# A change to a kernel

A Trainium2 kernel in Tile. Each change is traced through the code before it is run; then its result is given, and at the end why.

## The inputs

From the reference program:

~~~python
D_MODEL = 1024
BATCH = 1
SEQ = 256
DEPTH = 2
HEAD_DIM = 64
RWKV_HEADS = (D_MODEL // 2) // HEAD_DIM
FOX_HEADS = (D_MODEL // 2) // HEAD_DIM
RWKV_WIDTH = RWKV_HEADS * HEAD_DIM
FOX_WIDTH = FOX_HEADS * HEAD_DIM
MIX_WIDTH = RWKV_WIDTH + FOX_WIDTH
DECAY_LORA = int(max(32, round(1.8 * RWKV_WIDTH ** 0.5 / 32) * 32))
AAA_LORA = int(max(32, round(1.8 * RWKV_WIDTH ** 0.5 / 32) * 32))
GATE_LORA = int(max(32, round(0.6 * RWKV_WIDTH ** 0.8 / 32) * 32))
RWKV_COLS = 3 * RWKV_WIDTH + DECAY_LORA + AAA_LORA + GATE_LORA
FOX_COLS = 3 * FOX_WIDTH + FOX_HEADS
IN_COLS = RWKV_COLS + FOX_COLS
FOX_BLOCK = 128
CONV_WIDTH = 31
D_FF = 2816
N_EXPERTS = 8
TOP_K = 2
D_FF_EXPERT = 3584
LN_EPS = 1e-5
GN_EPS = 64e-5
DEEPNORM_ALPHA = (2.0 * DEPTH) ** 0.25
DEEPNORM_BETA = (8.0 * DEPTH) ** -0.25
N_EVEN = (DEPTH + 1) // 2
N_ODD = DEPTH // 2
kernel_name = "hybrid_rwkv7_fox_conformer_moe_deepnorm"
~~~

The reference program's inputs, by name, type and shape:

~~~text
x: float32 [1, 256, 1024]
mix_w_in: float32 [1, 1024, 3240]
rwkv_mu: float32 [1, 1696]
rwkv_w0: float32 [1, 512]
rwkv_w_up: float32 [1, 32, 512]
rwkv_a0: float32 [1, 512]
rwkv_a_up: float32 [1, 32, 512]
rwkv_g_up: float32 [1, 96, 512]
rwkv_k_k: float32 [1, 8, 64]
rwkv_k_a: float32 [1, 8, 64]
rwkv_r_k: float32 [1, 8, 64]
rwkv_gn_g: float32 [1, 8, 64]
rwkv_gn_b: float32 [1, 8, 64]
fox_b_f: float32 [1, 8]
mix_w_out: float32 [1, 1024, 1024]
mix_ln_g: float32 [1, 1024]
mix_ln_b: float32 [1, 1024]
ffn_w_gate: float32 [1, 1024, 2816]
ffn_w_up: float32 [1, 1024, 2816]
ffn_w_down: float32 [1, 2816, 1024]
ffn_ln_g: float32 [1, 1024]
ffn_ln_b: float32 [1, 1024]
conv_w_pw1: float32 [1, 1024, 2048]
conv_b_pw1: float32 [1, 2048]
conv_w_dw: float32 [1, 31, 1024]
conv_b_dw: float32 [1, 1024]
conv_ln_g: float32 [1, 1024]
conv_ln_b: float32 [1, 1024]
conv_w_pw2: float32 [1, 1024, 1024]
conv_b_pw2: float32 [1, 1024]
conv_post_ln_g: float32 [1, 1024]
conv_post_ln_b: float32 [1, 1024]
moe_w_router: float32 [1, 1024, 8]
moe_w_gate: float32 [1, 8, 1024, 3584]
moe_w_up: float32 [1, 8, 1024, 3584]
moe_w_down: float32 [1, 8, 3584, 1024]
moe_ln_g: float32 [1, 1024]
moe_ln_b: float32 [1, 1024]
~~~

## The kernel

This version passes the check below. Parts that the changes do not touch are left out, as marked.

~~~python
import math
from contextlib import ExitStack
import numpy as np
import concourse.bass as bass
import concourse.bacc as bacc
import concourse.tile as tile
from concourse import mybir
F32 = mybir.dt.float32
F32R = mybir.dt.float32r
BF16 = mybir.dt.bfloat16
I32 = mybir.dt.int32
AF = mybir.ActivationFunctionType
ALU = mybir.AluOpType
AX = mybir.AxisListType
P = 128
T = 256
D = 1024
NK = D // P
FF = 2816
NE = 8
FE = 3584
CW = 31
NQ = (6, 6, 6, 6, 6, 6, 7, 7)
NV = tuple(max(CW - 4 * q, 0) for q in NQ)
ALPHA = math.sqrt(2.0)
LN_EPS = 1e-5
GN_EPS = 64e-5
NEG = -1.0e30
_PAR = {}
def _par_cols():
    n = 0
    for name, w in (
        ("mu_r", 4), ("mu_k", 4), ("mu_v", 4), ("mu_a", 1), ("mu_b", 1), ("a0", 4), ("k_k", 4), ("k_a", 4),
        ("r_k", 4), ("gn_g", 4), ("gn_b", 4), ("b_f", 1), ("ln1_g", 8), ("ln1_b", 8), ("ln2_g", 8),
        ("ln2_b", 8), ("b_pw1", 16), ("b_dw", 8), ("cln_g", 8), ("cln_b", 8), ("pln_g", 8), ("pln_b", 8),
        ("w_dw", 4 * sum(NQ)), ("w_dv", sum(NV)),
    ):
        _PAR[name] = (n, w)
        n += w
    return n
NPAR = _par_cols()
_CST, _CST0 = {}, {}
def _cst_cols(d, *cols):
    n = 0
    for name, w in cols:
        d[name] = (n, w)
        n += w
    return n
NCST = _cst_cols(_CST, ("ident", 128), ("iota", 128), ("ustr", 256), ("lt8", 64), ("id32", 32), ("s8", 8))
# ... lines 50 to 53 left out
    def put(name, a):
        d, t = (_CST, c) if name in _CST else (_CST0, c0)
        o, w = d[name]
        t[:, o : o + w] = a
# ... lines 58 to 85 left out
class Trunk:
    def __init__(self, ctx, tc, a, out, dbg=None):
        self.ctx, self.tc, self.nc, self.a, self.out = ctx, tc, tc.nc, a, out
        self.dbg_out = dbg or {}
        self.n, self.turn = 0, {"a": 0, "b": 0, "h": 0}
        self.pin, self.pins = None, []
    def dbg(self, name, ap):
        if name in self.dbg_out:
            self.nc.sync.dma_start(self.dbg_out[name], ap)
    def par(self, name, j=0, rows=slice(0, P)):
        o, w = _PAR[name]
        return self.parT[rows, o + j : o + j + 1]
    def cst(self, name, rows=slice(0, P)):
        d, t = (_CST, self.cstT) if name in _CST else (_CST0, self.cst0T)
        o, w = d[name]
        return t[rows, o : o + w]
    def halves(self, tag):
        self.n += 1
        pool = self.ap if tag == "x" else self.mp
        return [pool.tile([P, NK, T], F32R, tag=tag + q, name=f"{tag}{q}_{self.n}") for q in "hl"]
    def tok(self):
        self.n += 1
        return self.tp.tile([P, 2, D], F32, tag="tok", bufs=2, name=f"tok_{self.n}")
    def row(self, i, pool=None):
        self.n += 1
        t = (pool or self.rp).tile([P, D], F32, tag="row", bufs=3 if pool is None else 1, name=f"row_{self.n}")
        self.nc.gpsimd.dma_start(t, self.a["rows"][i : i + 1].to_broadcast([P, D]))
        return t
    def psum(self, name, tag="b"):
        i = self.turn[tag]
        self.turn[tag] = (i + 1) % 4
        return self.qsum(name, {"a": "ggff", "b": "rrry"}[tag][i])
    def tmp(self, pool, shape, tag, bufs=2, dtype=F32):
        self.n += 1
        return pool.tile(shape, dtype, tag=tag, bufs=bufs, name=f"{tag}_{self.n}")
    def wload(self, *srcs, pool=None):
        self.n += 1
        w = (pool or self.wp).tile([P, 2048], F32, tag="w", name=f"w_{self.n}")
        for view, src in srcs:
            self.nc.sync.dma_start(view(w), src)
        return w
    def wsplit(self, w):
        nc = self.nc
        nk, c = w.shape[1:]
        g = nk // (-(-nk * c // 1024))
        parts = []
        for k in range(0, nk, g):
            wh, wl = [t[:, : g * c].rearrange("p (k c) -> p k c", k=g) for t in self.hpair()]
            pa, pv = self.pins.pop(0) if self.pins else (None, None)
            with self.behind(pa):
                self.split_act = nc.scalar.activation(wh, w[:, k : k + g], AF.Copy)
            with self.behind(pv):
                self.split_ins = nc.vector.tensor_tensor(wl, w[:, k : k + g], wh.bitcast(F32), op=ALU.subtract)
            parts.append((wh, wl))
        return lambda k: (parts[k // g][0][:, k % g], parts[k // g][1][:, k % g])
    def behind(self, pin):
        return self.tc.issue_after(pin.ins) if pin is not None else ExitStack()
    def hpair(self):
        self.turn["h"] += 1
        return self.hring[(self.turn["h"] - 1) % self.nring]
    def hpairs(self, pool, *ids):
        return [[pool.tile([P, 1024], F32R, name=f"w{q}{i}") for q in "hl"] for i in ids]
    def wcols(self, dram, c0, ncols, k0=0, nk=NK):
        v = lambda w: w[:, : nk * ncols].rearrange("p (k c) -> p k c", k=nk)
        w = self.wload((v, dram[k0 * P : (k0 + nk) * P, c0 : c0 + ncols].rearrange("(k p) c -> p k c", p=P)))
        return v(w)
    def rsqrt(self, dst, src, eps=0.0):
# ... lines 153 to 157 left out
        y = self.sm.tile(shape, F32, tag=f"rsy{shape[-1]}", bufs=1, name=f"rsy_{self.n}")
# ... lines 159 to 164 left out
    def exp_ln_table(self):
        self.nc.scalar.preload_act_table_set("natural_log_exp_and_others")
    def split_psum(self, hi, lo, src, scale=None):
        nc = self.nc
        nc.scalar.activation(hi, src, AF.Copy)
        nc.vector.tensor_tensor(lo, src, hi.bitcast(F32), op=ALU.subtract)
    def gemm_cm(self, outs, w, xh, xl):
        nc = self.nc
        for k in range(NK):
            wh, wl = w(k)
            for ps, c0, n, first in outs:
                cols = slice(c0, c0 + n)
                nc.tensor.matmul(ps, wh[:, cols], xh[:, k], start=first and k == 0, stop=False, skip_group_check=True)
                nc.tensor.matmul(ps, wh[:, cols], xl[:, k], start=False, stop=False, skip_group_check=True)
                nc.tensor.matmul(ps, wl[:, cols], xh[:, k], start=False, stop=k == NK - 1, skip_group_check=True)
    def setup(self):
        nc, ctx, tc = self.nc, self.ctx, self.tc
        self.cp = ctx.enter_context(tc.tile_pool(name="cp", bufs=1))
        self.wp = ctx.enter_context(tc.tile_pool(name="wp", bufs=4, side="right"))
        self.hring = self.hpairs(ctx.enter_context(tc.tile_pool(name="hr", bufs=1, side="right")), *range(4))
        self.nring = 3
        self.t1 = ctx.enter_context(ExitStack())
        self.mp = self.t1.enter_context(tc.tile_pool(name="mp", bufs=1, side="right"))
        self.sm = ctx.enter_context(tc.tile_pool(name="sm", bufs=2))
        self.ap = ctx.enter_context(tc.tile_pool(name="ap", bufs=1))
        self.parT = self.cp.tile([P, NPAR], F32, name="parT")
        self.wrT = self.cp.tile([P, NK, 32], F32, name="wrT")
        self.aI = [self.cp.tile([P, P], F32R, name="aI" + q) for q in "hl"]
        self.cstT = self.cp.tile([P, NCST], F32, name="cstT")
    def layer0_mix(self):
        nc, tc, a = self.nc, self.tc, self.a
        ctx = ExitStack()
        self.l0 = l0 = ctx.enter_context(tc.tile_pool(name="l0", bufs=1))
        self.psx = self.ctx.enter_context(ExitStack())
        self.ps = self.psx.enter_context(tc.tile_pool(name="pq", bufs=1, space=bass.MemoryType.PSUM))
        fl = lambda ap: ap.rearrange("p k t -> p (k t)")
        xT = self.wp.tile([P, 2048], F32, tag="w", name="xT")
        wl = self.wp.tile([P, 2048], F32, tag="w", name="wlora")[:, : NK * 168]
# ... lines 203 to 206 left out
        wup = l0.tile([33, 512], F32, name="wup")
        nc.gpsimd.dma_start(wup, a["wup"])
        agup = l0.tile([P, 512], F32, name="agup")
        nc.gpsimd.dma_start(agup, a["agup"])
        nc.gpsimd.dma_start(self.cstT, a["cst"])
        self.cst0T = l0.tile([P, NCST0], F32, name="cst0T")
        nc.gpsimd.dma_start(self.cst0T, a["cst0"])
        xh, xl = self.halves("x")
        wv = wl.rearrange("p (k c) -> p k c", k=NK)
        wlo = []
        for q in range(2):
# ... lines 218 to 222 left out
        omu = l0.tile([P, 14], F32, name="omu")
# ... lines 224 to 226 left out
        def shift(dst, ps, i, rows=slice(0, P)):
            nc.scalar.activation(dst, ps, AF.Copy, scale=omu[rows, i : i + 1])
            nc.vector.scalar_tensor_tensor(dst[:, 1:T], ps[:, 0 : T - 1], muc(i, rows), dst[:, 1:T],
                                           op0=ALU.mult, op1=ALU.add)
# ... lines 231 to 243 left out
        self.sg = sg = l0.tile([P, T], F32, name="sg")
        nc.scalar.activation(sg[64:128], la[64:128], AF.Sigmoid)
        nc.scalar.activation(sg[0:32], lb[0:32], AF.Sigmoid)
        self.lw = lw = l0.tile([P, 2, 512], F32, name="lw")
# ... lines 248 to 251 left out
        self.aT = aT = l0.tile([P, 4, T], F32, name="aT")
# ... lines 253 to 290 left out
    def out_begin(self):
        self.oacc = [[self.qsum("acc", t) for t in ts] for ts in (("g", "g"), ("f", "f"))]
    def add_rows(self, acc, xh, xl):
        nc = self.nc
        ah, al = self.aI
        for tb in range(2):
            ts = slice(tb * P, (tb + 1) * P)
            for k in range(NK):
                o = acc[tb][k // 4][:, (k % 4) * P : (k % 4 + 1) * P]
                nc.tensor.matmul(o, xh[:, k, ts], ah, start=False, stop=False, skip_group_check=True)
                nc.tensor.matmul(o, xh[:, k, ts], al, start=False, stop=False, skip_group_check=True)
                nc.tensor.matmul(o, xl[:, k, ts], ah, start=False, stop=False, skip_group_check=True)
    def out_rows(self, g):
        return self.wrows(self.a["w_out"], 2 * g), self.mixh, self.mixl, 2 * g
    def out_part(self, g, first=False):
        self.gemm_tok_part(self.oacc, *self.out_rows(g), first)
    def qsum(self, name, tag="r"):
        self.n += 1
        return self.ps.tile([P, 512], F32, tag=tag, name=f"{name}_{self.n}", bufs={"g": 2, "r": 3, "y": 1, "f": 2}[tag])
    def pair(self, tag, bufs=1):
        return self.tmp(self.l0, [P, 2, T], tag, bufs)
    def par2(self, name, G):
        o, w = _PAR[name]
        return self.parT[:, o + 2 * G : o + 2 * G + 2].unsqueeze(2).to_broadcast([P, 2, T])
    def rwkv_in(self, G, xh, xl, shift):
        nc = self.nc
        q = {"G": G}
        for i, nm in enumerate(("r", "k", "v")):
            w = self.wsplit(self.wcols(self.a["w_in"], 512 * i + 2 * G * P, 2 * P))
            q[nm] = self.pair(nm, 2)
            ps = self.qsum("rkv", "g")
            self.gemm_cm([(ps[:, b * T : (b + 1) * T], b * P, P, b == 0) for b in range(2)], w, xh, xl)
            for b in range(2):
                shift(q[nm][:, b], ps[:, b * T : (b + 1) * T], 4 * i + 2 * G + b)
        return q
    def rwkv_prep(self, q):
# ... lines 327 to 371 left out
        for b in range(2):
            pt = self.qsum("tok", "f")
            for n, src in enumerate((v[:, b, 0:P], v[:, b, P:T], kt[:, b, 0:P], bt[:, b, 0:P])):
                nc.tensor.transpose(pt[:, n * P : (n + 1) * P], src, ident)
            nc.scalar.activation(tok[:, b].rearrange("p i c -> p (i c)"), pt, AF.Copy)
# ... lines 377 to 382 left out
    def rwkv_scores(self, q):
# ... lines 384 to 386 left out
        for b in range(2):
            for c in range(2):
                cs = slice(c * P, (c + 1) * P)
                sT = self.tmp(self.l0, [P, 2, 4, P], "sT", 5)
                for h in range(2):
                    hs = slice(64 * h, 64 * h + 64)
                    ps = self.qsum("sc")
                    for n, lh in enumerate((bt, kt)):
                        nc.tensor.matmul(ps[:, n * T : (n + 1) * T], lh[hs, b, cs],
                                         kr[hs, b, c].rearrange("p i t -> p (i t)"), start=n == 0, stop=n == 1,
# ... lines 397 to 399 left out
    def rwkv_inverse(self, q):
        nc = self.nc
        NI = 8
# ... lines 403 to 412 left out
        X = v3(self.tmp(self.l0, [P, T], "X", 1))
        Y = v3(self.tmp(self.l0, [P, T], "Y", 1))
        def level(l):
            bm = self.tmp(self.l0, sh, "bm", 2)
            nc.vector.tensor_tensor(bm, bd, lvl[:, l].unsqueeze(1).to_broadcast(sh), op=ALU.mult)
            return bm
# ... lines 419 to 541 left out
    def fox_decay(self, zf):
# ... lines 543 to 553 left out
        lf = l0.tile([P, 16], F32, name="lf")
# ... lines 555 to 559 left out
        self.ncb = ncb = l0.tile([72, T], BF16, name="ncb")
# ... lines 561 to 567 left out
        self.idb = l0.tile([P, P], BF16, name="idb")
        self.mkb = l0.tile([P, P], BF16, name="mkb")
        self.s8 = l0.tile([72, 8], BF16, name="s8")
# ... lines 571 to 577 left out
    def fox_values(self, xh, xl):
        nc, l0, w_in = self.nc, self.l0, self.a["w_in"]
        self.vt = vt = l0.tile([P, 2, 512], F32, name="vt")
        pv = [self.qsum("fv", "g") for _ in range(2)]
        for kk in range(2):
            wv = self.wsplit(self.wcols(w_in, 2720, 512, 4 * kk, 4))
            for k in range(4):
                wh, wl = wv(k)
                for tb in range(2):
# ... lines 587 to 589 left out
                    nc.tensor.matmul(pv[tb], xh[:, kx, ts], wl, start=False, stop=False)
                    nc.tensor.matmul(pv[tb], xl[:, kx, ts], wh, start=False, stop=kx == NK - 1)
        nc.scalar.activation(vt[:, 0], pv[0], AF.Copy)
        nc.vector.tensor_copy(vt[:, 1], pv[1])
    def fox_qk(self, G, xh, xl):
        nc = self.nc
        qk = []
        for i, c0 in enumerate((1696, 2208)):
            w = self.wsplit(self.wcols(self.a["w_in"], c0 + 2 * G * P, 2 * P))
            ps = self.qsum("fqk", "g")
            self.gemm_cm([(ps[:, b * T : (b + 1) * T], b * P, P, b == 0) for b in range(2)], w, xh, xl)
            t = self.pair(f"fq{i}")
            nc.scalar.activation(t.rearrange("p b t -> p (b t)"), ps, AF.Copy, scale=1.0 if i else 0.125)
            qk.append(t)
        return qk
# ... lines 605 to 642 left out
    def gemm_tok(self, acc, dram, sh, sl, fin):
        for g in range(2):
            self.gemm_tok_part(acc, self.wrows(dram, 2 * g), sh, sl, 2 * g)
        self.gemm_tok_end(acc, [(self.wrows(dram, 2 * g), sh, sl, 2 * g) for g in (2, 3)], fin, True)
    def wrows(self, dram, k0):
        v = lambda w: w.rearrange("p (k c) -> p k c", k=2)
        return v(self.wload((v, dram[k0 * P : (k0 + 2) * P].rearrange("(k p) c -> p k c", p=P))))
    def tok_products(self, acc, ws, sh, sl, k0, k, tb, hfs, start=False):
        nc = self.nc
        wh, wl = ws(k)
        ts = slice(tb * P, (tb + 1) * P)
        mm = lambda hf, l, r, st: nc.tensor.matmul(acc[tb][hf], l[:, k0 + k, ts], r[:, 512 * hf : 512 * hf + 512],
                                                   start=st, stop=False, skip_group_check=True)
        for hf in hfs:
            mm(hf, sh, wh, start)
            mm(hf, sh, wl, False)
        for hf in hfs:
            mm(hf, sl, wh, False)
    def gemm_tok_part(self, acc, w, sh, sl, k0, first=False):
        ws = self.wsplit(w)
        for k in range(2):
            for tb in range(2):
                self.tok_products(acc, ws, sh, sl, k0, k, tb, (0, 1), first and k == 0)
    def gemm_tok_end(self, acc, parts, fin, early=False):
        ws = {}
        order = [(0, 0, 0, 0), (0, 0, 1, 0), (0, 1, 0, 0), (1, 0, 0, 1), (1, 0, 1, 1), (1, 1, 0, 1), (1, 1, 1, 1)]
        order.insert(5 if early else 3, (0, 1, 1, 0))
        for n, tb, hf, done in order:
            w, sh, sl, k0 = parts[n]
            if n not in ws:
                ws[n] = self.wsplit(w)
            for k in range(2):
                self.tok_products(acc, ws[n], sh, sl, k0, k, tb, (hf,))
            if done and fin:
                fin(tb, hf, acc[tb][hf])
# ... lines 678 to 691 left out
    def stats(self, z, st, hf):
        self.nc.vector.bn_stats(st[:, hf], z[:, 512 * hf : 512 * hf + 512])
    def moments(self, st):
        mv = self.tmp(self.sm, [P, 2], "bmv")
        self.nc.vector.bn_aggr(mv, st.rearrange("p a b -> p (a b)"))
        return mv
# ... lines 698 to 702 left out
        def fin(tb, hf, ps):
            zh = z[:, tb, 512 * hf : 512 * hf + 512]
            if res is not None:
                nc.vector.tensor_tensor(zh, zh, ps, op=ALU.add)
                ps = zh
            src[tb][hf] = ps
            nc.vector.bn_stats(st[tb][:, hf], ps)
            if hf == 1:
                rs, nm = self.rstd(self.moments(st[tb]))
                for q in range(2):
                    self.pin_act = nc.scalar.activation(z[:, tb, 512 * q : 512 * q + 512], src[tb][q], AF.Identity, scale=rs, bias=nm)
        return z, fin
    def transposed(self, z, take):
        nc = self.nc
        ps = [self.psum("tr") for _ in range(4)]
        v = lambda k: ps[k // 2][:, (k % 2) * T : (k % 2 + 1) * T]
        for tb in range(2):
            for k in range(NK):
                nc.tensor.transpose(v(k)[:, tb * P : (tb + 1) * P], z[:, tb, k * P : (k + 1) * P], self.cst("ident"))
        for k in range(NK):
            take(k, v(k))
    def norm_halves(self, z, nm):
        nc = self.nc
        xh, xl = self.halves("x")
        def take(k, ps):
            g, b = self.par(nm + "_g", k), self.par(nm + "_b", k)
            ta = nc.scalar.activation(xh[:, k], ps, AF.Identity, scale=g, bias=b)
            t = self.tmp(self.sm, [P, T], "nt")
            nc.vector.tensor_scalar(t, ps, g, b, op0=ALU.mult, op1=ALU.add)
            takes.append((ta, nc.vector.tensor_tensor(xl[:, k], t, xh[:, k].bitcast(F32), op=ALU.subtract)))
# ... lines 733 to 735 left out
        return xh, xl
    def rows_scaled(self, gi, extra=None):
        nc = self.nc
        g, b = self.row(gi), self.row(gi + 1)
        nc.gpsimd.tensor_scalar(g, g, ALPHA, None, op0=ALU.mult)
        nc.gpsimd.tensor_scalar(b, b, ALPHA, None, op0=ALU.mult)
        if extra is not None:
            nc.gpsimd.tensor_tensor(b, b, self.row(extra), op=ALU.add)
        return g, b
    def residual(self, z, rows):
        nc = self.nc
        g, b = rows
        for tb in range(2):
            nc.vector.tensor_tensor(z[:, tb], z[:, tb], g, op=ALU.mult)
            nc.vector.tensor_tensor(z[:, tb], z[:, tb], b, op=ALU.add)
    def out_norm(self):
        self.nring = 4
        self.tp = self.ctx.enter_context(self.tc.tile_pool(name="tp", bufs=1))
        self.rpx = self.ctx.enter_context(ExitStack())
        self.rp = self.rpx.enter_context(self.tc.tile_pool(name="rp", bufs=1))
        self.nc.gpsimd.dma_start(self.wrT, self.a["w_r"])
        self.xtok, fin = self.norm()
        for tb in range(2):
            for hf in range(2):
                fin(tb, hf, self.oacc[tb][hf])
        return self.norm_halves(self.xtok, "ln1")
    def ffn(self, xh, xl):
# ... lines 763 to 766 left out
        with tc.tile_pool(name="fp", bufs=2) as fp:
            nch = FF // T
            prev, ends = None, []
            for c in range(nch + 1):
                if c < nch:
                    ps = [self.psum("gu") for _ in range(2)]
                    for q, nm in enumerate(("wg1", "wu1")):
                        w = self.wsplit(self.wcols(a[nm], c * T, T))
                        self.gemm_cm([(ps[i][:, q * T : (q + 1) * T], i * P, P, q == 0) for i in range(2)], w, xh, xl)
                    hh = self.tmp(fp, [P, 2, T], "hh", 2, F32R)
                    hl = self.tmp(fp, [P, 2, T], "hl", 2, F32R)
                    for i in range(2):
                        s = self.tmp(fp, [P, T], "silu")
                        nc.scalar.activation(s, ps[i][:, :T], AF.Silu)
                        last = nc.vector.tensor_tensor(s, s, ps[i][:, T:], op=ALU.mult)
                        nc.scalar.activation(hh[:, i], s, AF.Copy)
                        nc.vector.tensor_tensor(hl[:, i], s, hh[:, i].bitcast(F32), op=ALU.subtract)
                if c > 0:
                    prev = (self.wrows(a["wd1"], 2 * (c - 1)), *prev, 0)
                    if c < nch - 1:
                        self.gemm_tok_part(acc, *prev, c == 1)
                    else:
                        ends.append(prev)
                prev = (hh, hl)
                if c == 1:
                    with tc.issue_after(last.ins):
# ... lines 793 to 797 left out
    def conv(self, xh, xl):
# ... lines 799 to 801 left out
        cp = ctx.enter_context(tc.tile_pool(name="cvp", bufs=1))
        cv = cp.tile([P, NK, T], F32, name="cv")
        ones = cp.tile([P, P], F32, name="ones")
        with self.behind(self.pin):
            nc.vector.memset(ones, 1.0)
        hs = [cp.tile([P, 4, T + 4 * (max(NQ) - 1)], F32, name=f"h4_{n}") for n in range(2)]
# ... lines 808 to 813 left out
        gl = [cp.tile([P, mv + T], F32, name=f"glu_{n}") for n in range(2)]
# ... lines 815 to 820 left out
        NS = 6
        bp = cp.tile([1, D], F32, name="bp")
        nc.gpsimd.dma_start(bp, a["rows"][4:5])
        b2 = cp.tile([1, P + 2 * D], F32R, name="b2")
# ... lines 825 to 829 left out
        mc = self.tmp(cp, [P, 2, T], "mc", 1)
        for i in range(NK):
            w = self.wload(
                (lambda w: w.rearrange("p (k c) -> p k c", k=NK)[:, :, 0:P],
                 a["w_pw1"][:, i * P : (i + 1) * P].rearrange("(k p) c -> p k c", p=P)),
                (lambda w: w.rearrange("p (k c) -> p k c", k=NK)[:, :, P:],
                 a["w_pw1"][:, D + i * P : D + (i + 1) * P].rearrange("(k p) c -> p k c", p=P)))
            w = self.wsplit(w.rearrange("p (k c) -> p k c", k=NK))
            ps = self.psum("pw1")
            self.gemm_cm([(ps[:, q * T : (q + 1) * T], q * P, P, q == 0) for q in range(2)], w, xh, xl)
# ... lines 840 to 845 left out
            for g in range(4):
                for j in range(4):
                    n = min(T, T + 4 * (nq - 1) - (pad - j))
                    dst, src = h[32 * j : 32 * j + 32, g, pad - j : pad - j + n], s[32 * g : 32 * g + 32, 0:n]
                    if (g + j) % 2 if i == NK - 1 else j < 2 or g % 2:
                        lcopy = nc.scalar.activation(dst, src, AF.Copy)
                    else:
# ... lines 853 to 871 left out
            else:
                last = nc.vector.tensor_scalar(c, pc[:, :T], self.par("b_dw", i), None, op0=ALU.add)
            if i < NS:
                nc.tensor.matmul(sm[:, :T], ones, c, start=i == 0, stop=i == NS - 1)
            if i == NS - 1:
                nc.scalar.activation(mean, sm[:, :T], AF.Copy, scale=1.0 / (NS * P))
            for k in range(0 if i == NS - 1 else i, i + 1) if i >= NS - 1 else ():
                with tc.issue_after(last.ins):
                    nc.vector.tensor_tensor(cv[:, k], cv[:, k], mean, op=ALU.subtract)
                if k >= NS:
                    nc.tensor.matmul(sm[:, :T], ones, c, start=k == NS, stop=k == NK - 1)
                s = self.tmp(cp, [P, T], "glu", 2)
                nc.scalar.activation(s, cv[:, k], AF.Square)
                nc.tensor.matmul(sv[:, :T], ones, s, start=k == 0, stop=k == NK - 1)
        acc = [[self.psum("acc") for _ in range(2)] for _ in range(2)]
        for tb in range(2):
# ... lines 888 to 908 left out
        sh, sl = self.halves("m")
        for i in range(NK):
            with self.behind(last if i > 1 else lvar):
                nc.vector.tensor_tensor(cv[:, i], cv[:, i], mean, op=ALU.subtract)
# ... lines 913 to 919 left out
    def router(self, mp, rows):
        nc = self.nc
        x3 = self.xtok
        pos = mp.tile([P, 2, 2, NE], F32, name="pos")
        self.cnt = mp.tile([P, NE], F32, name="cnt")
        self.cnt0 = mp.tile([1, 1], I32, name="cnt0")
        self.xx = self.halves("x")
        self.acc = self.tok()
        xT = self.acc.rearrange("p b d -> p (b d)").rearrange("p (k t) -> p k t", k=NK)
        lp = self.psum("lp", "a")
        def take(k, ps):
            nc.scalar.activation(xT[:, k], ps, AF.Identity, scale=self.par("pln_g", k), bias=self.par("pln_b", k))
            j = k % 4
            nc.tensor.matmul(lp[32 * j : 32 * j + 32, :T], self.wrT[:, k], xT[:, k], start=k < 4, stop=k >= 4,
                             tile_position=(0, 32 * j), skip_group_check=True)
# ... lines 935 to 944 left out
        self.L = L = mp.tile([P, 2, NE], F32, name="L")
# ... lines 946 to 956 left out
        self.sel = sel = mp.tile([P, 2, NE], F32, name="sel")
# ... lines 958 to 964 left out
        cc = mp.tile([P, 2 * NE], F32, name="cc")
# ... lines 966 to 973 left out
        self.dup = mp.tile([P, 1], F32, name="dup")
# ... lines 975 to 977 left out
        self.gate = mp.tile([P, 2, NE], F32, name="gate")
        NS = NE - 1
        self.srt = mp.tile([1, 2 * NS], I32, name="srt")
        self.sgate = mp.tile([P, 2, NS], F32, name="sgate")
        self.spos = mp.tile([P, 2, 2, NS], F32, name="spos")
        self.sdup = mp.tile([P, NS], F32, name="sdup")
        self.first = (self.gate[:, :, 0:1], pos[:, :, :, 0:1], self.dup)
    def gates(self):
        nc, L, gate = self.nc, self.L, self.gate
        mx = self.tmp(self.mo, [P, 2], "mx", 1)
        nc.vector.tensor_reduce(mx, L, axis=AX.X, op=ALU.max, negate=True)
        for tb in range(2):
            nc.scalar.activation(gate[:, tb], L[:, tb], AF.Exp, bias=mx[:, tb : tb + 1])
        nc.vector.tensor_tensor(gate, gate, self.sel, op=ALU.mult)
        den = self.tmp(self.mo, [P, 2], "den", 1)
        nc.vector.tensor_reduce(den, gate, axis=AX.X, op=ALU.add)
        nc.vector.reciprocal(den, den)
# ... lines 995 to 997 left out
    def sort(self):
        nc, mp = self.nc, self.mo
        NS = NE - 1
        sh = [P, NS, NS]
        c = self.cnt[:, 1:]
        cj, ce = c.unsqueeze(1).to_broadcast(sh), c.unsqueeze(2).to_broadcast(sh)
        lt = self.cst("lt8").rearrange("p (e j) -> p e j", e=NE)[:, 0:NS, 0:NS]
        t = lambda tag, s: self.tmp(mp, s, tag, 1)
        g, q, rk = t("sg", sh), t("sq", sh), t("srk", [P, NS])
        nc.vector.tensor_tensor(q, cj, ce, op=ALU.is_equal)
        nc.vector.tensor_tensor(q, q, lt, op=ALU.mult)
        nc.vector.tensor_tensor(g, cj, ce, op=ALU.is_gt)
        nc.vector.tensor_tensor(g, g, q, op=ALU.add)
        nc.vector.tensor_reduce(rk, g, axis=AX.X, op=ALU.add)
        io = self.cst("iota")
        oh = t("sg", sh)
        nc.vector.tensor_tensor(oh, rk.unsqueeze(1).to_broadcast(sh), io[:, 0:NS].unsqueeze(2).to_broadcast(sh), op=ALU.is_equal)
        f = t("ssf", [P, 2 * NS])
        q = t("sq", sh)
        nc.vector.tensor_tensor(q, oh, io[:, 1 : NE].unsqueeze(1).to_broadcast(sh), op=ALU.mult)
        nc.vector.tensor_reduce(f[:, :NS], q, axis=AX.X, op=ALU.add)
        q = t("sq", sh)
        nc.vector.tensor_tensor(q, oh, cj, op=ALU.mult)
        nc.vector.tensor_reduce(f[:, NS:], q, axis=AX.X, op=ALU.add)
        nc.vector.tensor_copy(self.srt, f[0:1])
        nc.vector.tensor_scalar(self.sdup, f[:, NS:], 64.5, None, op0=ALU.is_lt)
        nc.vector.scalar_tensor_tensor(self.sdup[:, 3:], f[:, NS : NS + 1].to_broadcast([P, NS - 3]), P + 0.5,
                                       self.sdup[:, 3:], op0=ALU.is_gt, op1=ALU.mult)
        sh2 = [P, 2, NS, NS]
        ob = oh.unsqueeze(1).to_broadcast(sh2)
        for src, dst in ((self.gate, self.sgate), (self.pos[:, 0], self.spos[:, 0])):
            q2 = t("sq2", sh2)
            nc.vector.tensor_tensor(q2, src[:, :, 1:].unsqueeze(2).to_broadcast(sh2), ob, op=ALU.mult)
            nc.vector.tensor_reduce(dst, q2, axis=AX.X, op=ALU.add)
        nc.vector.tensor_scalar(self.spos[:, 1], self.spos[:, 0], -128.0, None, op0=ALU.add)
    def gather(self, ex, b, dup):
        nc = self.nc
        xe, oht = ex["x"][b], ex["o"][b]
        io = self.cst("iota")
        if dup:
            it = self.tmp(self.mo, [P, P], "it", 1)
            nc.vector.scalar_tensor_tensor(it, self.wrap, ex["dup"], io, op0=ALU.mult, op1=ALU.add)
            io = it
        oh = self.tmp(self.mo, [P, 2, P], "oh", 1)
        for tb in range(2):
            self.oh_ins = nc.vector.tensor_scalar(oh[:, tb], io, ex["pos"][:, b, tb], None, op0=ALU.is_equal)
        x3 = self.xtok
        for dq in range(2):
            ps = self.mpsum("ga", "t")
            for i in range(4):
                d = 4 * dq + i
                for tb in range(2):
                    nc.tensor.matmul(ps[:, i * P : (i + 1) * P], x3[:, tb, d * P : (d + 1) * P], oh[:, tb],
                                     start=tb == 0, stop=tb == 1)
            ks = slice(4 * dq, 4 * dq + 4)
            self.split_psum(xe[:, ks, 0], xe[:, ks, 1], ps.rearrange("p (k t) -> p k t", k=4))
        ps = self.mpsum("ot", "t")
        for tb in range(2):
            nc.tensor.transpose(ps[:, tb * P : (tb + 1) * P], oh[:, tb], self.cst("ident"))
        nc.scalar.activation(oht, ps[:, :T], AF.Copy)
    def scatter(self, ex, b):
        nc = self.nc
        oht = ex["o"][b]
        yh, yl = self.ye
        for tb in range(2):
            for hf in range(2):
                hs = slice(512 * hf, 512 * hf + 512)
                ps = self.mpsum("sca", "t")
                nc.tensor.matmul(ps, oht[:, tb * P : (tb + 1) * P], yh[:, hs], start=True, stop=False)
                nc.tensor.matmul(ps, oht[:, tb * P : (tb + 1) * P], yl[:, hs], start=False, stop=True)
                nc.vector.scalar_tensor_tensor(self.acc[:, tb, hs], ps, ex["gate"][:, tb], self.acc[:, tb, hs],
                                               op0=ALU.mult, op1=ALU.add)
    def evac_y(self, src):
        nc = self.nc
        for hf in range(2):
            hs = slice(512 * hf, 512 * hf + 512)
            nc.scalar.activation(self.ye[0][:, hs], src[hf], AF.Copy)
            nc.vector.tensor_tensor(self.ye[1][:, hs], src[hf], self.ye[0][:, hs].bitcast(F32), op=ALU.subtract)
    def mpsum(self, name, tag):
        self.n += 1
        return self.ps.tile([P, 512], F32, tag=tag, name=f"{name}_{self.n}", bufs={"y": 2, "gu": 4, "t": 2}[tag])
    def egran(self, w, ex, kind, c, i):
        e, a = ex["e"], self.a["w" + kind]
        if kind == "d":
            nk, r0, cs = 2, 4 * c + 2 * i, slice(0, D)
        else:
            nk, r0, cs = 4, 4 * i, slice(c * 512, (c + 1) * 512)
        rows = slice(r0 * P, (r0 + nk) * P)
        if isinstance(e, int):
            src = a[e, rows, cs].rearrange("(k p) c -> p k c", p=P)
        else:
            src = a[bass.ds(e, 1), rows, cs].rearrange("o (k p) c -> p (o k) c", p=P)
        v = w.rearrange("p (k c) -> p k c", k=nk)
        self.nc.sync.dma_start(v, src)
        return v
    def project(self, ex, kind, c, nb, twin, granule):
        nc = self.nc
        ps = [self.mpsum("gu", "gu") for _ in range(nb)]
        for i in range(2):
            w = granule(ex, kind, c, i)
            for b in range(nb):
                xe = ex["x"][b]
                for k in range(4):
                    kk = 4 * i + k
                    wh, wl = w(k)
                    st, sp = kk == 0, kk == NK - 1
                    if twin:
                        xt = xe[:, kk].rearrange("p i t -> p (i t)")[:, 64:192]
                        nc.tensor.matmul(ps[b], xt, wh, start=st, stop=False)
                        nc.tensor.matmul(ps[b], xt, wl, start=False, stop=sp)
                    else:
                        nc.tensor.matmul(ps[b], xe[:, kk, 0], wh, start=st, stop=False)
                        nc.tensor.matmul(ps[b], xe[:, kk, 0], wl, start=False, stop=False)
                        nc.tensor.matmul(ps[b], xe[:, kk, 1], wh, start=False, stop=sp)
        return ps
    def hidden_twin(self, gate, up):
        nc, mo = self.nc, self.mo
        s = []
        for src in (gate, up):
            t = self.tmp(mo, [P, 512], "sl", 2)
            nc.scalar.activation(t, src, AF.Copy)
            s.append(t)
        ps = self.mpsum("ht", "t")
        for q in range(2):
            for i in range(4):
                nc.tensor.matmul(ps[:, q * T + i * 64 : q * T + (i + 1) * 64], s[q][:, i * P : (i + 1) * P], self.sum64,
                                 start=True, stop=True)
        h = self.tmp(mo, [P, T], "hs", 2)
        nc.scalar.activation(h, ps[:, :T], AF.Silu)
        nc.vector.tensor_tensor(h, h, ps[:, T:], op=ALU.mult)
        hx = self.tmp(mo, [P, 4, P], "hx", 2, F32R)
        hv = h.rearrange("p (k t) -> p k t", k=4)
        nc.scalar.activation(hx[:, :, 0:64], hv, AF.Copy)
        nc.vector.tensor_tensor(hx[:, :, 64:], hv, hx[:, :, 0:64].bitcast(F32), op=ALU.subtract)
        return hx, None
    def silu(self, gate, s=None):
        s = self.tmp(self.mo, [P, 512], "sl", 2) if s is None else s
        self.nc.scalar.activation(s, gate, AF.Silu)
        return s
    def hidden(self, s, up, dst=None):
        nc, mo = self.nc, self.mo
        nc.vector.tensor_tensor(s, s, up, op=ALU.mult)
        ps = self.mpsum("ht", "t")
        for i in range(4):
            nc.tensor.transpose(ps[:, i * P : (i + 1) * P], s[:, i * P : (i + 1) * P], self.cst("ident"))
        hh, hl = dst or [self.tmp(mo, [P, 4, P], t, 2, F32R) for t in ("hx", "lx")]
        self.split_psum(hh, hl, ps.rearrange("p (k t) -> p k t", k=4))
        return hh, hl
    def moe(self):
        nc, tc, a = self.nc, self.tc, self.a
        nch = FE // 512
        nw = 4
        self.mo = mo = self.ctx.enter_context(tc.tile_pool(name="mo", bufs=2))
        one = lambda name, shape, dt=F32: mo.tile(shape, dt, name=name, bufs=1)
        NX, NP = 2, 2
        wx = self.ctx.enter_context(tc.tile_pool(name="wx", bufs=1))
        wt = [wx.tile([P, 2048], F32, name=f"wx{i}") for i in range(NX)]
        wt += [self.wp.tile([P, 2048], F32, tag="w", name=f"wt{i}") for i in range(nw)]
        nw += NX
        self.t1.close()
        hr = self.ctx.enter_context(tc.tile_pool(name="hr2", bufs=1, side="right"))
        t = self.turn["h"]
        hring = [self.hring[(t + i) % 4] for i in range(4)] + self.hpairs(hr, 4, 5)
        NH = len(hring)
        hi = [0]
        def hpair():
            hi[0] += 1
            return hring[(hi[0] - 1) % NH]
        self.hpair = hpair
        order = [("g", 0, 0), ("g", 0, 1), ("u", 0, 0), ("u", 0, 1), ("g", 1, 0), ("g", 1, 1), ("u", 1, 0), ("u", 1, 1),
                 ("d", 0, 0), ("d", 0, 1)]
        early = {o: self.egran(wt[i], dict(e=0), *o) for i, o in enumerate(order[:nw])}
        wi = [0]
        ready = {}
        def granule(ex, *o):
            if (ex["n"], o) in ready:
                return ready[ex["n"], o]
            w = early.get(o) if ex["n"] == 0 else None
            if w is None:
                w = self.egran(wt[wi[0] % nw], ex, *o)
            wi[0] += 1
            return self.wsplit(w)
        ysum = [one(f"ys{b}", [P, D]) for b in range(2)]
        for j, t in enumerate(ysum):
            nc.gpsimd.dma_start(t, a["rows"][5 + j : 6 + j].to_broadcast([P, D]))
        self.router(mo, ysum)
        self.psx.close()
        self.ps = self.ctx.enter_context(tc.tile_pool(name="mps", bufs=2, space=bass.MemoryType.PSUM))
        self.sum64 = one("sum64", [P, 64])
        ident = self.cst("ident")
        nc.vector.tensor_tensor(self.sum64, ident[:, 0:64], ident[:, 64:P], op=ALU.add)
        self.wrap = one("wrap", [P, P])
        nc.vector.memset(self.wrap[:, 0:64], 0.0)
        nc.vector.memset(self.wrap[:, 64:P], -64.0)
        self.ye = [one("ye" + q, [P, D], F32R) for q in "hl"]
        xe = [t.rearrange("p k (i t) -> p k i t", i=2) for t in self.xx]
        xe += [one(f"xe{i}", [P, NK, 2, P], F32R) for i in range(2, 4)]
        sb = [one(f"sb{b}", [P, 512]) for b in range(2)]
        hb = [[one(f"h{q}{b}", [P, 4, P], F32R) for q in "hl"] for b in range(2)]
        oht = [one(f"oht{i}", [P, T], F32R) for i in range(5)]
        def expert(i):
            if i == 0:
                gate, pos, dup = self.first
                return dict(n=0, e=0, gate=gate, pos=pos, dup=dup, x=[xe[0], xe[3]], o=[oht[0], oht[4]])
            r = i - 1
            ex = dict(n=i, gate=self.sgate[:, :, r : r + 1], pos=self.spos[:, :, :, r : r + 1], dup=self.sdup[:, r : r + 1])
            if r == 0:
                ex.update(x=[xe[2], xe[3]], o=[oht[3], oht[4]])
            else:
                ex.update(x=[xe[r % 2], xe[3]], o=[oht[r % 3], oht[4]])
            return ex
        exs = [expert(i) for i in range(NE)]
        big = exs[1]
        self.gather(exs[0], 0, True)
        with tc.issue_after(self.oh_ins.ins), tc.issue_after(self.l4_ins.ins):
            for i, o in enumerate(order[: NH // 2]):
                ready[0, o] = self.wsplit(early.pop(o))
                n = nw + i
                early[order[n]] = self.egran(wt[n % nw], dict(e=0), *order[n])
            wi[0] = NH // 2
        def down(ex, c, nb, twin, hts, acc):
            ws = [granule(ex, "d", c, i) for i in range(2)]
            for b in range(nb):
                hh, hl = hts[b]
                own = acc is None or b > 0
                po = [self.mpsum("y", "gu") for _ in range(2)] if own else acc
                for k in range(4):
                    wh, wl = ws[k // 2](k % 2)
                    st = k == 0 and (own or c == 0)
                    sp = k == 3 and (own or c == nch - 1)
                    for hf in range(2):
                        hs = slice(512 * hf, 512 * hf + 512)
                        nc.tensor.matmul(po[hf], hh[:, k], wh[:, hs], start=st, stop=False)
                        nc.tensor.matmul(po[hf], hh[:, k], wl[:, hs], start=False, stop=twin and sp)
                    if not twin:
                        for hf in range(2):
                            hs = slice(512 * hf, 512 * hf + 512)
                            nc.tensor.matmul(po[hf], hl[:, k], wh[:, hs], start=False, stop=sp)
                if own:
                    for hf in range(2):
                        hs = slice(512 * hf, 512 * hf + 512)
                        if c == 0:
                            nc.vector.tensor_copy(ysum[b][:, hs], po[hf])
                        else:
                            nc.vector.tensor_tensor(ysum[b][:, hs], ysum[b][:, hs], po[hf], op=ALU.add)
        cols = lambda t: [t[:, 512 * hf : 512 * hf + 512] for hf in range(2)]
        def arm(i, nxt, nb, twin, nbig, hooks):
            me = exs[i]
            if nb == 2:
                self.gather(me, 1, False)
            prev = None
            for c in range(nch + 1):
                if c < nch:
                    gate = self.project(me, "g", c, nb, twin, granule)
                    if not twin:
                        s = [self.silu(gate[b]) for b in range(nb)]
                    up = self.project(me, "u", c, nb, twin, granule)
                    if twin:
                        hts = [self.hidden_twin(gate[0], up[0])]
                    else:
                        hts = [self.hidden(s[b], up[b], hb[c % 2] if b else None) for b in range(nb)]
                if prev is not None:
                    if c == nch:
                        phase(i, nch - 1, nbig)
                    down(me, c - 1, nb, twin, prev, yp)
                prev = hts
                if c < nch - 1:
                    phase(i, c, nbig)
                if c in hooks:
                    hooks[c]()
            if nxt is not None and "e" in exs[nxt]:
                for o in order[:NP]:
                    ready[nxt, o] = granule(exs[nxt], *o)
            if nb == 2:
                self.evac_y(cols(ysum[1]))
                self.scatter(me, 1)
        def phase(i, c, n):
            if c not in extra.get(i, ()):
                return
            k = sum(len(v) for j, v in extra.items() if j < i) + extra[i].index(c)
            cc, kind = k // 3, "gud"[k % 3]
            if kind == "g":
                ps = self.project(big, "g", cc, n, False, granule)
                for b in range(n):
                    self.silu(ps[b], sb[b])
            elif kind == "u":
                ps = self.project(big, "u", cc, n, False, granule)
                for b in range(n):
                    self.hidden(sb[b], ps[b], hb[b])
            else:
                down(big, cc, n, False, hb, None)
                if cc == nch - 1:
                    for b in range(n):
                        self.evac_y(cols(ysum[b]))
                        self.scatter(big, b)
        def load(t, hi, engines=mybir.ALL_ENGINES):
            return nc.values_load(t, engines=engines, min_val=0, max_val=hi)
        def last_rows():
            for j in range(2):
                nc.sync.dma_start(self.xtok[:, j], self.a["rows"][7 + j : 8 + j].to_broadcast([P, D]))
        def last_sums():
            with tc.issue_after(self.split_ins.ins), tc.issue_after(self.split_act.ins):
                self.evac_y(yp)
        def ranks():
            with tc.issue_after(self.split_ins.ins):
                self.gates()
                self.sort()
        yp = [self.mpsum("yp", "y") for _ in range(2)]
        cnt = load(self.cnt0[0:1, 0:1], T)
        extra = {4: (2, 3, 4, 5, 6), 5: (0, 1, 3, 4, 6), 6: (0, 1, 3, 4, 6), 7: (0, 1, 2, 3, 4, 5)}
        segs = [0, 2, 3, 4, 5, 6, 7]
        cb = None
        for s, i in enumerate(segs):
            ex = exs[i]
            nxt = segs[s + 1] if s + 1 < len(segs) else None
            def hooks(nbig):
                h = {}
                def add(n, f):
                    g = h.get(n)
                    h[n] = f if g is None else (lambda: (g(), f()))
                if s > 0:
                    add(0, last_sums)
                    add(0, lambda: self.scatter(exs[segs[s - 1]], 0))
                if i == 0:
                    add(1, ranks)
                if i == 4:
                    for b in range(nbig):
                        add(1, lambda b=b: self.gather(big, b, False))
                if nxt is not None:
                    add(4, lambda: self.gather(exs[nxt], 0, True))
                else:
                    add(2, last_rows)
                return h
            w0, h0 = wi[0], hi[0]
            def go(nb, twin, nbig=0):
                wi[0], hi[0] = w0, h0
                for o in order:
                    ready.pop((nxt, o), None)
                arm(i, nxt, nb, twin, nbig, hooks(nbig))
            if i < 4:
                with tc.If(cnt > P) as c1:
                    go(2, False)
                with c1.Else():
                    with tc.If(cnt > 64) as c2:
                        go(1, False)
                    with c2.Else():
                        go(1, True)
            else:
                with tc.If(cb > P) as c1:
                    with tc.If(cnt > 64) as c2:
                        go(1, False, 2)
                    with c2.Else():
                        go(1, True, 2)
                with c1.Else():
                    go(1, False, 1)
            if nxt is not None:
                NS = NE - 1
                r = nxt - 1
                for j in range(r, min(r + 2, NS)) if s == 0 else range(r + 1, min(r + 2, NS)):
                    exs[j + 1]["e"] = load(self.srt[0:1, j : j + 1], NS, [mybir.EngineType.SP])
                cnt = load(self.srt[0:1, NS + r : NS + r + 1], T)
                if nxt == 4:
                    big["e"] = load(self.srt[0:1, 0:1], NS, [mybir.EngineType.SP])
                    cb = load(self.srt[0:1, NS : NS + 1], T)
        self.evac_y(yp)
        self.scatter(exs[segs[-1]], 0)
        z = self.acc
        g, b = self.xtok[:, 0], self.xtok[:, 1]
        for tb in range(2):
            st = self.tmp(self.sm, [P, 2, 6], "bst")
            for hf in range(2):
                self.stats(z[:, tb], st, hf)
            rs, nm = self.rstd(self.moments(st))
            for hf in range(2):
                hs = slice(512 * hf, 512 * hf + 512)
                nc.scalar.activation(z[:, tb, hs], z[:, tb, hs], AF.Identity, scale=rs, bias=nm)
                nc.vector.tensor_tensor(z[:, tb, hs], z[:, tb, hs], g[:, hs], op=ALU.mult)
                nc.vector.tensor_tensor(z[:, tb, hs], z[:, tb, hs], b[:, hs], op=ALU.add)
                nc.sync.dma_start(self.out[tb * P : (tb + 1) * P, hs], z[:, tb, hs])
def _layout(inp):
    f = lambda n: np.asarray(inp[n])[0]
    col = lambda v: np.ascontiguousarray(v.reshape(-1, P).T)
    x = f("x")
    w_in = f("mix_w_in")
    mu = f("rwkv_mu")
    par = np.zeros((P, NPAR), np.float32)
    def put(name, a, rows=slice(0, P)):
        o, w = _PAR[name]
        par[rows, o : o + w] = a
    put("mu_r", col(mu[0:512]))
    put("mu_k", col(mu[512:1024]))
    put("mu_v", col(mu[1024:1536]))
    put("mu_a", mu[1536:1664][:, None])
    put("mu_b", mu[1664:1696][:, None], slice(0, 32))
    put("a0", col(f("rwkv_a0")))
    for n in ("k_k", "k_a", "r_k", "gn_g", "gn_b"):
        put(n, col(f("rwkv_" + n).reshape(-1)))
    put("b_f", f("fox_b_f")[:, None], slice(32, 40))
    for n, s in (("ln1_g", "mix_ln_g"), ("ln1_b", "mix_ln_b"), ("ln2_g", "ffn_ln_g"), ("ln2_b", "ffn_ln_b"),
                 ("b_pw1", "conv_b_pw1"), ("b_dw", "conv_b_dw"), ("cln_g", "conv_ln_g"), ("cln_b", "conv_ln_b"),
                 ("pln_g", "conv_post_ln_g"), ("pln_b", "conv_post_ln_b")):
        put(n, col(f(s)))
    wd = f("conv_w_dw")
    wd = np.concatenate([wd, np.zeros((1, D), np.float32)], 0)
    four = lambda b, q: wd[: 4 * q, b * P : (b + 1) * P].reshape(q, 4, 4, 32).transpose(1, 3, 0, 2).reshape(P, -1)
    put("w_dw", np.concatenate([four(b, q) for b, q in enumerate(NQ)], 1))
    put("w_dv", np.concatenate([wd[4 * q : CW, b * P : (b + 1) * P].T for b, q in enumerate(NQ)], 1))
    cst, cst0 = _constants()
    lora = np.concatenate([w_in[:, 1536:1696], w_in[:, 3232:3240]], 1)
    return {
        "x": x,
        "xT": x.T.reshape(NK, P, T).transpose(1, 0, 2),
        "par": par,
        "cst": cst,
        "cst0": cst0,
        "wlora": lora.reshape(NK, P, 168).transpose(1, 0, 2).reshape(P, NK * 168),
        "wup": np.concatenate([f("rwkv_w_up"), f("rwkv_w0")[None]], 0),
        "agup": np.concatenate([f("rwkv_g_up")[64:96], f("rwkv_a_up"), f("rwkv_g_up")[0:64]], 0),
        "w_in": w_in,
        "w_out": f("mix_w_out"),
        "wg1": f("ffn_w_gate"),
        "wu1": f("ffn_w_up"),
        "wd1": f("ffn_w_down"),
        "w_pw1": f("conv_w_pw1"),
        "w_pw2": f("conv_w_pw2"),
        "rows": np.stack([f(n) for n in ("mix_ln_g", "mix_ln_b", "ffn_ln_g", "ffn_ln_b", "conv_b_pw2",
                                          "conv_post_ln_g", "conv_post_ln_b", "moe_ln_g", "moe_ln_b")]),
        "w_r": np.concatenate([f("moe_w_router").reshape(NK, P, NE).transpose(1, 0, 2), np.zeros((P, NK, 32 - NE), np.float32)], 2),
        "wg": f("moe_w_gate"),
        "wu": f("moe_w_up"),
        "wd": f("moe_w_down"),
    }
def trunk(tc, a, out):
    with ExitStack() as ctx:
        t = Trunk(ctx, tc, a, out)
        t.setup()
        t.layer0_mix()
        xh, xl = t.out_norm()
        xh, xl = t.ffn(xh, xl)
        t.conv(xh, xl)
        t.moe()
def kernel(**inputs):
# ... lines 1440 to 1442 left out
    for name, v in _layout(inputs).items():
        v = np.ascontiguousarray(v)
        arrays[f"in_{name}_dram"] = v
        args[name] = nc.dram_tensor(f"in_{name}_dram", v.shape, mybir.dt.from_np(v.dtype), kind="ExternalInput").ap()
    out = nc.dram_tensor("out_0_dram", (T, D), F32, kind="ExternalOutput").ap()
# ... lines 1448 to 1452 left out
~~~

## The check

Each version is built for the chip and then run in the instruction-level simulator with its race detector on. The run must end, and the outputs must be finite and agree with the reference within bounds. A version can fail by a data race, a semaphore race, a deadlock, NaN or inf, wrong values, a read of memory that it has not written, or a refusal by the build. The simulator fills memory that was never written with NaN and refuses most reads of bytes that still belong to an earlier tile. Tile gives a tile its slot at its first write; tiles of one tag take their slots in the order in which the code first writes them, while other ready work may be reordered; a deadlock over slots is found when the kernel is built.

## Change 1, to the kernel above

~~~diff
--- before.py
+++ after.py
@@ -1154,6 +1154,9 @@
         wt = [wx.tile([P, 2048], F32, name=f"wx{i}") for i in range(NX)]
         wt += [self.wp.tile([P, 2048], F32, tag="w", name=f"wt{i}") for i in range(nw)]
         nw += NX
+        spare = [mo.tile([P, 2048], F32, tag=t, name=f"w_{t}", bufs=1) for t in ("xe2", "ye")]
+        NS = len(spare)
+        NB = 3
         self.t1.close()
         hr = self.ctx.enter_context(tc.tile_pool(name="hr2", bufs=1, side="right"))
         t = self.turn["h"]
@@ -1165,8 +1168,9 @@
             return hring[(hi[0] - 1) % NH]
         self.hpair = hpair
         order = [("g", 0, 0), ("g", 0, 1), ("u", 0, 0), ("u", 0, 1), ("g", 1, 0), ("g", 1, 1), ("u", 1, 0), ("u", 1, 1),
-                 ("d", 0, 0), ("d", 0, 1)]
-        early = {o: self.egran(wt[i], dict(e=0), *o) for i, o in enumerate(order[:nw])}
+                 ("d", 0, 0), ("d", 0, 1), ("g", 2, 0), ("g", 2, 1), ("u", 2, 0), ("u", 2, 1)]
+        place = lambda n: wt[n] if n < NB else spare[n - NB] if n < NB + NS else wt[(n - NS) % nw]
+        early = {o: self.egran(place(n), dict(e=0), *o) for n, o in enumerate(order[: nw + NS])}
         wi = [0]
         ready = {}
         def granule(ex, *o):
@@ -1174,7 +1178,7 @@
                 return ready[ex["n"], o]
             w = early.get(o) if ex["n"] == 0 else None
             if w is None:
-                w = self.egran(wt[wi[0] % nw], ex, *o)
+                w = self.egran(place(wi[0]), ex, *o)
             wi[0] += 1
             return self.wsplit(w)
         ysum = [one(f"ys{b}", [P, D]) for b in range(2)]
@@ -1189,9 +1193,10 @@
         self.wrap = one("wrap", [P, P])
         nc.vector.memset(self.wrap[:, 0:64], 0.0)
         nc.vector.memset(self.wrap[:, 64:P], -64.0)
-        self.ye = [one("ye" + q, [P, D], F32R) for q in "hl"]
+        ye = mo.tile([P, 2, D], F32R, tag="ye", name="ye", bufs=1)
+        self.ye = [ye[:, i] for i in range(2)]
         xe = [t.rearrange("p k (i t) -> p k i t", i=2) for t in self.xx]
-        xe += [one(f"xe{i}", [P, NK, 2, P], F32R) for i in range(2, 4)]
+        xe += [mo.tile([P, NK, 2, P], F32R, tag=f"xe{i}", name=f"xe{i}", bufs=1) for i in range(2, 4)]
         sb = [one(f"sb{b}", [P, 512]) for b in range(2)]
         hb = [[one(f"h{q}{b}", [P, 4, P], F32R) for q in "hl"] for b in range(2)]
         oht = [one(f"oht{i}", [P, T], F32R) for i in range(5)]
@@ -1210,11 +1215,11 @@
         big = exs[1]
         self.gather(exs[0], 0, True)
         with tc.issue_after(self.oh_ins.ins), tc.issue_after(self.l4_ins.ins):
-            for i, o in enumerate(order[: NH // 2]):
+            for n, o in enumerate(order[:NB]):
                 ready[0, o] = self.wsplit(early.pop(o))
-                n = nw + i
-                early[order[n]] = self.egran(wt[n % nw], dict(e=0), *order[n])
-            wi[0] = NH // 2
+                o = order[nw + NS + n]
+                early[o] = self.egran(place(nw + NS + n), dict(e=0), *o)
+            wi[0] = NB
         def down(ex, c, nb, twin, hts, acc):
             ws = [granule(ex, "d", c, i) for i in range(2)]
             for b in range(nb):
~~~

### Trace

1. The hunks in order.
 - a: two `spare` tiles in pool `mo`, [P, 2048] F32, tags "xe2" and "ye", bufs=1; `NS = 2`, `NB = 3` in `moe`.
 - b: `order` grows from 10 to 14 entries; `place(n)` maps a granule number to a tile; `early` now loads `nw + NS` = 8 granules.
 - c: the late load in `granule` uses `place(wi[0])`.
 - d: `ye` becomes one tile [P, 2, D] F32R, tag "ye", and `self.ye` holds its two halves; `xe2` and `xe3` get explicit tags.
 - e: the early split loop runs over `order[:NB]`, loads numbers 8 to 10, and sets `wi[0] = NB`.

2. Space and shapes. `xe2` is 8·2·128·4 = 8192 bytes per partition, and `spare[0]` is 2048·4 = 8192. `ye` is 2·1024·4 = 8192, which before was two tiles of 4096, and `spare[1]` is 8192. Both shared tags keep their size, so `mo` does not grow. `self.ye[0][:, hs]` is still [P, 512] in F32R, a legal ScalarE output and a legal matmul moving operand. Nothing fails here.

3. Values of `place`, with nw = 6 and NS = 2. n = 0, 1, 2 give wt[0..2]; 3 gives spare[0]; 4 gives spare[1]; 5, 6, 7 give wt[3], wt[4], wt[5]; 8, 9, 10 give wt[0..2]; 11 gives wt[3]. The first eight loads use eight different tiles. Each spare is first written by its `egran` DMA, before the router.

4. The early split loop. Trip n=0 pops ("g",0,0) in wt[0], splits it and loads order[8] = ("d",0,0) into wt[0]. Trip 2 pops ("u",0,0) in wt[2] and loads order[10] = ("g",2,0) into wt[2]. The split precedes the overwrite of each tile in code order, and Tile tracks that dependency. NH is 6 and each granule takes two pairs, so NH // 2 = 3 = NB: the ring use is unchanged. `o` is rebound inside the body after the pop, and the next trip rebinds it, so no harm follows.

5. Do the granules consumed in segment 0 match their numbers? For c=0: g00, g01, u00 come from `ready`, and u01 from `early` with wi 3 to 4. For c=1: g10 (number 4), g11 (5), u10 (6), u11 (7), d00 (8), d01 (9). For c=2: g20 (10) is in `early`; g21 is not, so `place(11)` = wt[3], whose number 5 was split at c=1. The sequence agrees, and order[11..13] are never loaded early. The weight values are right.

6. Is `NS` stable for the lambda? Later in `moe` stands `NS = NE - 1`, in the same function, so after segment 0 `place` sees NS = 7. Then `n < NB + NS` means n < 10. By that point wi is 3 + (42 − 3) + 2 = 44, from 7 chunks of 6 granules and the two for the next expert. So place(44) = wt[(44−7)%6] = wt[1], where NS = 2 would give wt[0]. Every load past `early` is followed at once by its own `wsplit`, so a skipped tile changes rotation, not data. During segment 0 itself NS is still 2, even across its three `go` calls. The rebinding is harmless.

7. Tag "xe2". `spare[0]` holds number 3 (u01), read by `wsplit` inside each branch of segment 0. The tile `xe2` is `exs[1]["x"][0]`, first written by `self.gather(big, b, False)` in the hook of segment 4. All readers of spare[0] come in segment 0, hence before that write, and the slot can pass on.

8. Tag "ye". `spare[1]` holds number 4, ("g",1,0), which the pre-split does not touch, since that stops at number 2. Its reads are thus in `project(me, "g", 1, ...)` within `arm`. `go` is traced three times for i=0: `go(2, False)` under `tc.If(cnt > P)`, then `go(1, False)` and `go(1, True)` under the Else. `early.get(o)` does not remove the entry, so all three traces read spare[1].

9. Where is the tile `ye` first written? `evac_y` writes `self.ye[0][:, hs]`. Its calls are `last_sums` (s > 0 only), the last "d" phase (segment 7), the kernel's end, and in `arm`:
 `if nb == 2: self.evac_y(cols(ysum[1]))`.
 For i=0 the first trace has nb=2, so the first write of `ye` lies at the end of the If body of segment 0. In code order this gives: DMA write of spare[1]; If body reads spare[1] at c=1; If body writes `ye`; Else bodies read spare[1] twice more.

10. Can the slot be handed over there? The tag has bufs=1 and spare[1] owns the slot. A tile's release depends on all its accessors, and two of those are in the Else, after the If body. The write of `ye` needs that release before it can be placed. The Else directly follows its If, and each block is scheduled as one unit, so the Else reads cannot move ahead of the `ye` write. The write waits for the release, the release for the Else reads, and the Else reads for the If body that contains the write. At run time only one branch executes, but the allocation is made over the traced instructions, with both branches in them.

11. Could the two halves or a second slot break the cycle? `ye` is a single tile with one slot, and both `self.ye` halves are views of it. No other slot exists under the tag. The read through `early` in the Else is of the same `spare[1]` object, not a reload. The cycle stands.

12. Remaining places. `xe3` keeps its own tag and is written by `gather(me, 1, False)` with nobody else in its slot. No semaphore is written by hand. Omitted lines of `router` set `l4_ins`, which the diff does not alter.

13. Weighing. The space, the numbering and the rebinding of `NS` close. The tag "xe2" closes because its next owner appears only in segment 4. The tag "ye" does not: its next owner appears inside the first If body while the Else still reads the old owner. The forecast is a slot deadlock found when the kernel is built. The lesser possibility is that releases are handled per branch in a way the printed lines do not show, which could then yield a read of bytes belonging to another tile, or a pass.

Verdict before the run: it deadlocks (chance of passing: 7 in 100).

### Result

The version deadlocked.

~~~text
DeadlockException: Deadlock detected!
Tile ye_5633 (needed by I-7213, InstActivation from kernel.py::1074) is waiting for a slot of tag 'ye' (without tag= or offset=, a tile's tag is its name) of pool 'mo' (bufs=1); all of that tag's slots are held by w_ye_5522.
If the tiles on a line above must be live at the same time, raise bufs= for their tag or give some of them another tag.
  line 1453, in kernel: with tile.TileContext(nc) as tc:
~~~

## Trying a fix

Steps 8 to 10 found this: `ye_5633` waits for the one slot of 'ye', held by `w_ye_5522`, that is `spare[1]`, still read in the Else bodies. The "ye" spare must therefore hold a granule that is split before the first `tc.If`.

~~~diff
--- before.py
+++ after.py
@@ -1155,7 +1155,7 @@
         wt += [self.wp.tile([P, 2048], F32, tag="w", name=f"wt{i}") for i in range(nw)]
         nw += NX
-        spare = [mo.tile([P, 2048], F32, tag=t, name=f"w_{t}", bufs=1) for t in ("xe2", "ye")]
+        spare = [mo.tile([P, 2048], F32, tag=t, name=f"w_{t}", bufs=1) for t in ("ye", "xe2")]
         NS = len(spare)
-        NB = 3
+        NB = 2
         self.t1.close()
         hr = self.ctx.enter_context(tc.tile_pool(name="hr2", bufs=1, side="right"))
@@ -1216,9 +1216,10 @@
         self.gather(exs[0], 0, True)
         with tc.issue_after(self.oh_ins.ins), tc.issue_after(self.l4_ins.ins):
-            for n, o in enumerate(order[:NB]):
+            for n, o in enumerate(order[: NH // 2]):
                 ready[0, o] = self.wsplit(early.pop(o))
-                o = order[nw + NS + n]
-                early[o] = self.egran(place(nw + NS + n), dict(e=0), *o)
-            wi[0] = NB
+                if n < NB:
+                    o = order[nw + NS + n]
+                    early[o] = self.egran(place(nw + NS + n), dict(e=0), *o)
+            wi[0] = NH // 2
         def down(ex, c, nb, twin, hts, acc):
             ws = [granule(ex, "d", c, i) for i in range(2)]
~~~

Number 2 now sits in the "ye" spare and is split before any branch, so its release no longer depends on an Else. Number 3 sits in the "xe2" spare, whose next owner comes in segment 4. Numbers 8 and 9 reuse `wt[0]` and `wt[1]`; number 10 is loaded late into `wt[2]`, after number 4 is split. Six ring pairs and tile sizes stay the same. The remaining risk is a simulator fault that the build failure hid. Chance of passing: 88 in 100.

The patched version passed the check.

The run confirms that the slots of "ye" and "xe2" now pass on; the patched version was not run on a chip. The patch cures the fault and keeps both spares and the first eight loads. It gives up one load ahead of the branches: ("g", 2, 0) is now loaded inside each body. A tag of its own for the "ye" spare of change 1 would also end the wait, for 8192 bytes more per partition, if they fit.

## Why change 1 failed

The deciding rule is Tile's release after all accessors, with each block scheduled as one unit: under a one-slot tag, a tile's first write cannot stand in one body of an If while another body of it reads the slot's earlier owner, which was written before that If. The message confirms the held slot. Before the change, `early` loaded only into `wt`, and `self.ye` had two tiles with tags of their own, so no weight tile shared their slots.

On a chip. The build stops while the instructions are being ordered, so no program exists and nothing reaches a chip.

The trace in hindsight. Steps 8 to 10 decided it.

Step 6 is false in "3 + (42 − 3) + 2 = 44". `exs[2]` has no "e" until the loads after segment 0, so the two granules for the next expert are not taken there and `wi` is 42. Then `place(42)` is wt[35 % 6] = wt[5], against wt[4] with NS = 2. The step's closing still holds, since 42 is also past 10 and each such load is split at once.

The result settles step 13's doubt: the releases here are not handled per branch in a way that avoids the wait. The patched version bears out step 7: tag "xe2" still holds number 3, read in all three bodies of segment 0, and its slot passes on in segment 4.

To carry over. When a prefetched tile shares a one-slot tag with a later tile, list the prefetched tile's uses in every If and Else body and in the code after them, and check that the later tile's first write does not stand in any body of an If/Else that holds one of them, nor in a body that comes before one of them.
